# A change to a kernel

A Trainium2 kernel in Tile. Each change is traced through the code before it is run; then its result is given, and at the end why.

## The inputs

From the reference program:

~~~python
D_MODEL = 1024
BATCH = 1
SEQ = 512
DEPTH = 2
GRID_W = 64
CTX_LEN = 256
EPS = 1e-6
D_MIX = D_MODEL
A_WIDTH = D_MIX // 4
A_HEADS = 4
A_HEAD_DIM = A_WIDTH // A_HEADS
CHUNK = 128
B_WIDTH = D_MIX // 2
SSM_GROUP = 16
SSM_GROUPS = B_WIDTH // SSM_GROUP
SSM_STATE = 64
C_WIDTH = D_MIX - A_WIDTH - B_WIDTH
POOL_WINDOWS = (2, 4, 8, 16)
POOL_GROUP = C_WIDTH // len(POOL_WINDOWS)
D_IN = 2 * A_WIDTH + B_WIDTH + C_WIDTH
D_FF = ((-(-8 * D_MODEL // 3) + 255) // 256) * 256
kernel_name = "hybrid_gmlp_s5_pool_dit_prefix"
~~~

The reference program's inputs, by name, type and shape:

~~~text
x: float32 [1, 512, 1024]
c: float32 [1, 1024]
ctx: float32 [1, 256, 1024]
c_ctx: float32 [1024]
w_mod: float32 [2, 1024, 6144]
b_mod: float32 [2, 6144]
norm_mix_pre: float32 [2, 1024]
norm_mix_post: float32 [2, 1024]
norm_ffn_pre: float32 [2, 1024]
norm_ffn_post: float32 [2, 1024]
w_in: float32 [2, 1024, 1280]
w_out: float32 [2, 1024, 1024]
sgu_w: float32 [2, 4, 128, 128]
sgu_b: float32 [2, 4, 128]
ssm_lam_re: float32 [2, 2, 32, 64]
ssm_lam_im: float32 [2, 2, 32, 64]
ssm_log_dt: float32 [2, 2, 32]
ssm_b_re: float32 [2, 2, 32, 64, 16]
ssm_b_im: float32 [2, 2, 32, 64, 16]
ssm_c_re: float32 [2, 2, 32, 16, 64]
ssm_c_im: float32 [2, 2, 32, 16, 64]
ssm_d: float32 [2, 32, 16]
glu_w: float32 [2, 512, 512]
glu_b: float32 [2, 512]
pool_w: float32 [2, 4, 64, 64]
pool_scale: float32 [2, 256]
ffn_w_gate: float32 [2, 1024, 2816]
ffn_w_up: float32 [2, 1024, 2816]
ffn_w_down: float32 [2, 2816, 1024]
~~~

## The kernel

This version passes the check below.

~~~python
import math
from contextlib import ExitStack
from itertools import chain
import numpy as np
import concourse.bass as bass
import concourse.tile as tile
from concourse import mybir
from concourse._compat import with_exitstack
F32 = mybir.dt.float32
F32R = mybir.dt.float32r
AF = mybir.ActivationFunctionType
ALU = mybir.AluOpType
D = 1024
SEQ = 512
CTX = 256
DEPTH = 2
D_IN = 1280
D_FF = 2816
NF = D_FF // 128
G = 32
EPS = 1e-6
POOL_WINDOWS = (2, 4, 8, 16)
NCH = 96
NQ4 = 8
PRE_A = 6
FPB = 2
PI_DN = float(np.nextafter(np.float32(math.pi), np.float32(0)))
TWO_PI_1 = 6.28125
TWO_PI_2 = float(np.float32(np.round((2 * math.pi - TWO_PI_1) * 2.0 ** 21) / 2.0 ** 21))
TWO_PI_3 = float(np.float32(2 * math.pi - TWO_PI_1 - TWO_PI_2))
SIN_SCALE = float(np.nextafter(np.float32(2 * math.pi), np.float32(0)))
MAGIC = float(1.5 * 2 ** 23)
E32 = float(np.float32(math.e))
E_FIX = 1.0 - math.log(E32)
def host_consts():
    f = np.float32
    quarter = D // 4
    omega = (f(1.0) / (f(10000.0) ** (np.arange(quarter, dtype=f) / f(quarter)))).astype(f)
    r = np.arange(8, dtype=f)[:, None] * omega
    cc = np.arange(64, dtype=f)[:, None] * omega
    er = np.concatenate([np.sin(r), np.cos(r)], axis=-1).astype(f)
    ec = np.concatenate([np.sin(cc), np.cos(cc)], axis=-1).astype(f)
    ec = np.concatenate([ec, ec], axis=0)
    def win(n, w):
        t = np.arange(n)
        lo = np.clip(t - w // 2, 0, n)
        hi = np.clip(t - w // 2 + w, 0, n)
        m = np.zeros((n, n), np.float64)
        for i in range(n):
            m[i, lo[i]:hi[i]] = 1.0 / (hi[i] - lo[i])
        return m - np.eye(n)
    pl = np.zeros((128, 4, 128), f)
    pc = np.zeros((2, 128, 4, 256), f)
    for i, w in enumerate(POOL_WINDOWS):
        m = win(64, w).T
        pl[:64, i, :64] = m
        pl[64:, i, 64:] = m
        m = win(CTX, w).T
        pc[0, :, i, :] = m[:128]
        pc[1, :, i, :] = m[128:]
    dm = np.zeros((128, 16), f)
    par = np.zeros((128, 2), f)
    for p in range(128):
        dm[p, p % 16] = 1.0
        par[p, (p // 16) % 2] = 1.0
    m01 = np.ones((128, NCH), f)
    m01[:, 0] = 0.0
    jj = np.broadcast_to(np.arange(NCH, dtype=f), (128, NCH)).copy()
    return {"k_er": er, "k_ec": ec, "k_pl": pl, "k_pc": pc, "k_dm": dm, "k_par": par, "k_m01": m01, "k_j": jj,
            "k_id": np.eye(128, dtype=f)}
@with_exitstack
def tile_backbone(ctx, tc, A, out, dbg=None):
    nc = tc.nc
    V, S, GP, PE = nc.vector, nc.scalar, nc.gpsimd, nc.tensor
    dma = nc.sync.dma_start
    dmap = nc.gpsimd.dma_start
    PS = bass.MemoryType.PSUM
    cst = ctx.enter_context(tc.tile_pool(name="cst", bufs=1))
    big = ctx.enter_context(tc.tile_pool(name="big", bufs=5))
    wp = ctx.enter_context(tc.tile_pool(name="wp", bufs=2))
    q4p = ctx.enter_context(tc.tile_pool(name="q4p", bufs=NQ4))
    sp = ctx.enter_context(tc.tile_pool(name="sp", bufs=1))
    pp = ctx.enter_context(tc.tile_pool(name="pp", bufs=4, space=PS))
    dr = ctx.enter_context(tc.tile_pool(name="dr", bufs=1, space=bass.MemoryType.DRAM))
    cnt = [0]
    def nm(s):
        cnt[0] += 1
        return f"{s}_{cnt[0]}"
    def q4(shape, dt=F32, s="q4"):
        return q4p.tile(shape, dt, tag="q4", name=nm(s))
    def f4(shape, s):
        return q4p.tile(shape, F32, tag="f4", name=nm(s), bufs=2)
    def bigt(shape, dt, s="big"):
        return big.tile(shape, dt, tag="big", name=nm(s))
    def acc():
        return pp.tile([128, 512], F32, tag="acc", bufs=3, name=nm("acc"))
    def aux():
        return pp.tile([128, 512], F32, tag="aux", bufs=2, name=nm("aux"))
    def prt():
        return pp.tile([128, 512], F32, tag="pr", bufs=2, name=nm("pr"))
    def six(n):
        return (acc, aux, prt)[(0, 0, 0, 1, 1, 2)[n]]()
    def mdt():
        return pp.tile([128, 512], F32, tag="md", bufs=1, name=nm("md"))
    def dump(key, ap):
        if dbg is not None and key in dbg:
            dma(dbg[key], ap)
    def split(raw, hi, lo):
        S.copy(hi, raw)
        V.tensor_sub(lo, raw, hi)
    def wblock(src, shape):
        raw = wp.tile(shape, F32, tag="raw", name=nm("raw"), bufs=2)
        dma(raw, src)
        hi = wp.tile(shape, F32R, tag="whi", name=nm("whi"), bufs=2)
        lo = wp.tile(shape, F32R, tag="wlo", name=nm("wlo"), bufs=2)
        split(raw, hi, lo)
        return hi, lo
    def mm3(ps, lhi, llo, rhi, rlo, start, stop):
        PE.matmul(ps, lhi, rhi, start=start, stop=False, skip_group_check=True)
        PE.matmul(ps, lhi, rlo, start=False, stop=False, skip_group_check=True)
        PE.matmul(ps, llo, rhi, start=False, stop=stop, skip_group_check=True)
    def mm(ps, lhsT, rhs, start=True, stop=True, **k):
        PE.matmul(ps, lhsT, rhs, start=start, stop=stop, skip_group_check=True, **k)
    def bc(ap, shape):
        return ap.to_broadcast(shape)
    ident = cst.tile([128, 128], F32, name="ident")
    dma(ident, A["k_id"])
    rows = q4([16, 128], s="crows")
    dma(rows[0:8], A["c"].rearrange("b (k p) -> (b k) p", p=128))
    dma(rows[8:16], A["c_ctx"].rearrange("(k p) -> k p", p=128))
    dmask = cst.tile([128, 16], F32, name="dmask")
    par01 = cst.tile([128, 2], F32, name="par01")
    mask01 = cst.tile([128, 1, NCH], F32, name="mask01")
    mhalf = cst.tile([128, 1], F32, name="mhalf")
    V.memset(mhalf, -0.5)
    hpi = cst.tile([128, 1], F32, name="hpi")
    V.memset(hpi, 0.5 * math.pi)
    jrow = cst.tile([128, 1, NCH], F32, name="jrow")
    e_col = cst.tile([128, 1], F32, name="e_col")
    V.memset(e_col, E32)
    csil = cst.tile([128, 8, 32], F32, name="csil")
    V.memset(csil, 0.0)
    ps = aux()
    PE.transpose(ps[:, :16], rows, ident[:16, :16])
    S.activation(csil[:, :, 0], ps[:, 0:8], AF.Silu)
    S.activation(csil[:, :, 1], ps[:, 8:16], AF.Silu)
    vecT = cst.tile([128, 60], F32, name="vecT")
    cols = [cst.tile([128, 4, 2, 8], F32, name=f"cols{l}") for l in range(DEPTH)]
    def rsq(ss, n, scale):
        t = sp.tile([128, 4], F32, tag="rs1", name=nm("rs1"), bufs=4)
        r = sp.tile([128, 4], F32, tag="rs2", name=nm("rs2"), bufs=8)
        GP.tensor_scalar(t[:, :n], ss, scale, EPS, op0=ALU.mult, op1=ALU.add)
        GP.tensor_tensor(r[:, :n], t[:, :n], bc(mhalf, [128, n]), op=ALU.pow)
        return r
    def mod_rows(l, m, res):
        def tg(k):
            if l == 0 and m < 2 and k % 5 < 3:
                return dict(tag="raw", bufs=2)
            return dict(tag="rawm", bufs=2)
        ps = mdt()
        bm = wp.tile([1, 1024], F32, name=nm("bm"), **tg(4))
        dma(bm, A["b_mod"][l:l + 1, m * 1024:(m + 1) * 1024])
        for j in range(4):
            mm(ps[32 * j:32 * j + 32, :256], bc(ident[0:1, 0:1], [1, 32]),
               bm[:, 256 * j:256 * j + 256], start=True, stop=False, tile_position=(0, 32 * j))
        for k in range(8):
            raw = wp.tile([128, 1024], F32, name=nm("wm"), **tg(k))
            dma(raw, A["w_mod"][l, k * 128:(k + 1) * 128, m * 1024:(m + 1) * 1024])
            for j in range(4):
                mm(ps[32 * j:32 * j + 32, :256], csil[:, k, :], raw[:, 256 * j:256 * j + 256],
                   start=False, stop=k == 7, tile_position=(0, 32 * j))
            if k % 2 == 1:
                yield
        M = sp.tile([128, 256], F32, tag="M", name=nm("M"), bufs=1)
        S.copy(M, ps[:, :256])
        res.append(M)
    osel = cst.tile([128, 64], F32, name="osel")
    V.memset(osel, 0.0)
    V.memset(osel[:, 31:32], 1.0)
    def mod_rows_v(l, m, res, lanes):
        accs = [q4([128, 1024], s="macc") for _ in range(lanes)]
        for k in range(8):
            raw = wp.tile([128, 1024], F32, name=nm("wm"), tag="rawm", bufs=2)
            dma(raw, A["w_mod"][l, k * 128:(k + 1) * 128, m * 1024:(m + 1) * 1024])
            for r in range(lanes):
                c_ = csil[:, k, r:r + 1]
                if k == 0:
                    V.tensor_scalar(accs[r], raw, c_, None, op0=ALU.mult)
                else:
                    V.scalar_tensor_tensor(accs[r], raw, c_, accs[r], op0=ALU.mult, op1=ALU.add)
            yield
        bm = wp.tile([1, 1024], F32, name=nm("bm"), tag="rawm", bufs=2)
        dma(bm, A["b_mod"][l:l + 1, m * 1024:(m + 1) * 1024])
        ps = mdt()
        for j in range(4):
            c_ = slice(256 * j, 256 * j + 256)
            mm(ps[32 * j:32 * j + 32, :256], bc(ident[0:1, 0:1], [1, 32]), bm[:, c_], start=True, stop=False,
               tile_position=(0, 32 * j))
        for r in range(lanes):
            for j in range(4):
                mm(ps[32 * j:32 * j + 32, :256], osel[:, 31 - r:63 - r], accs[r][:, 256 * j:256 * j + 256],
                   start=False, stop=r == lanes - 1, tile_position=(0, 32 * j))
        M = sp.tile([128, 256], F32, tag="M", name=nm("M"), bufs=1)
        S.copy(M, ps[:, :256])
        res.append(M)
    def mod_cols(l, m, q, npcol, lanes=None):
        res = []
        yield from mod_rows(l, m, res) if lanes is None else mod_rows_v(l, m, res, lanes)
        M = res[0]
        ps = mdt()
        for h in range(2):
            PE.transpose(ps[:, 128 * h:128 * h + 128], M[:, 128 * h:128 * h + 128], ident)
        pv = ps[:, :256].rearrange("p (h j r) -> p h j r", h=2, j=4)
        for r in range(2):
            o = cols[l][:, q, r, :].rearrange("p (j h) -> p h j", h=2)
            if npcol is None:
                V.tensor_copy(o, pv[:, :, :, r])
            else:
                V.scalar_tensor_tensor(o, pv[:, :, :, r], 1.0,
                                       vecT[:, npcol:npcol + 8].rearrange("p (j h) -> p h j", h=2),
                                       op0=ALU.add, op1=ALU.mult)
        yield
    gd = {}
    def mod_G(l, m, lanes=None):
        res = []
        yield from mod_rows(l, m, res) if lanes is None else mod_rows_v(l, m, res, lanes)
        g_ = dr.tile([2, 4, 256], F32, name=nm("gd"))
        for r in range(2):
            dmap(g_[r], res[0][r:128:32, :])
        gd[l, m] = g_
        yield
    def load_G(l, m, lanes):
        nb = q4([128, 1024], s="nb")
        w = A["norm_mix_post" if m == 2 else "norm_ffn_post"]
        dma(nb, w[l:l + 1, :].to_broadcast([128, 1024]))
        Gs = {}
        for r in lanes:
            Gs[r] = q4([128, 1024], s="G")
            dma(Gs[r], gd[l, m][r:r + 1].rearrange("r j c -> r (j c)").to_broadcast([128, 1024]))
            V.tensor_mul(Gs[r], Gs[r], nb)
        return Gs
    def drain(g):
        for _ in g:
            pass
    def sumsq(x, junk):
        ss = sp.tile([128, 4], F32, tag="ss", name=nm("ss"), bufs=8)
        S.activation(junk, x, AF.Square, accum_out=ss[:, 0:1])
        return ss[:, 0:1]
    def norm_tile(x, xn=None):
        if xn is None:
            xn = q4([128, 1024], s="xn")
        ss = sumsq(x, xn)
        r = rsq(ss, 1, 1.0 / D)
        V.tensor_scalar(xn, x, r[:, 0:1], None, op0=ALU.mult)
        return xn
    def to_hT(l, sub, pr, xns, hhi, hlo):
        lane = 1 if pr == 0 else 0
        for k2 in range(4):
            ps = aux()
            for kk in range(2):
                for i in range(2):
                    k = 2 * k2 + kk
                    PE.transpose(ps[:, 256 * kk + 128 * i:256 * kk + 128 * i + 128],
                                 xns[i][:, 128 * k:128 * k + 128], ident)
            for kk in range(2):
                k = 2 * k2 + kk
                h32 = sp.tile([128, 256], F32, tag="h32", name=nm("h32"), bufs=2)
                S.activation(h32, ps[:, 256 * kk:256 * kk + 256], AF.Identity,
                             scale=cols[l][:, 2 * sub, lane, k:k + 1],
                             bias=cols[l][:, 2 * sub + 1, lane, k:k + 1])
                o = (slice(None), k, slice(256 * pr, 256 * pr + 256))
                V.tensor_copy(hhi[o], h32)
                V.tensor_sub(hlo[o], h32, hhi[o])
    xd = {}
    ssm = {}
    def ssm_params():
        n = [0]
        def st(s=None):
            n[0] += 1
            return sp.tile([128, 64], F32, tag=f"pr{n[0]}", name=nm("pr"))
        ldt = sp.tile([128, 4], F32, tag="ldt", name="ldt")
        dma(ldt[:, 0:1], A["ssm_log_dt"].rearrange("l k (g o) -> (l k g) o", o=1))
        raw = q4([128, 8, 64], s="praw")
        lre, lim = raw[:, 0], raw[:, 1]
        dma(lre, A["ssm_lam_re"].rearrange("l k g p -> (l k g) p"))
        dma(lim, A["ssm_lam_im"].rearrange("l k g p -> (l k g) p"))
        yield
        W = q4([128, 14, 64], s="pwork")
        R = q4([128, 6, 64], s="pres")
        def expo(o, x, fix):
            n_ = x.shape[1]
            GP.tensor_tensor(o, bc(e_col, [128, n_]), x, op=ALU.pow)
            V.tensor_scalar(fix, x, E_FIX, 1.0, op0=ALU.mult, op1=ALU.add)
            V.tensor_mul(o, o, fix)
        dt, x0, fx = ldt[:, 1:2], ldt[:, 2:3], ldt[:, 3:4]
        V.tensor_scalar(x0, ldt[:, 0:1], -87.0, None, op0=ALU.max)
        expo(dt, x0, fx)
        V.tensor_scalar(x0, ldt[:, 0:1], -87.0, None, op0=ALU.is_ge)
        V.tensor_mul(dt, dt, x0)
        a, th, k, r = W[:, 0], W[:, 1], W[:, 2], W[:, 3]
        V.tensor_scalar(a, lre, dt, None, op0=ALU.mult)
        V.tensor_scalar(th, lim, dt, None, op0=ALU.mult)
        V.tensor_scalar(k, th, 1.0 / (2 * math.pi), MAGIC, op0=ALU.mult, op1=ALU.add)
        V.tensor_scalar(k, k, MAGIC, None, op0=ALU.subtract)
        V.scalar_tensor_tensor(r, k, -TWO_PI_1, th, op0=ALU.mult, op1=ALU.add)
        V.scalar_tensor_tensor(r, k, -TWO_PI_2, r, op0=ALU.mult, op1=ALU.add)
        V.scalar_tensor_tensor(r, k, -TWO_PI_3, r, op0=ALU.mult, op1=ALU.add)
        V.tensor_scalar(r, r, -PI_DN, PI_DN, op0=ALU.max, op1=ALU.min)
        sr, cr, ea, tn = W[:, 12], W[:, 13], R[:, 5], R[:, 4]
        V.tensor_scalar(tn, r, 8.0 / (2 * math.pi), None, op0=ALU.mult)
        V.tensor_scalar(k, tn, MAGIC, None, op0=ALU.add)
        V.tensor_scalar(k, k, MAGIC, None, op0=ALU.subtract)
        V.tensor_sub(tn, tn, k)
        sh, E1, t = W[:, 4], W[:, 5], W[:, 6]
        S.activation(sr, r, AF.Sin)
        S.activation(sh, r, AF.Sin, scale=0.5)
        V.tensor_mul(sh, sh, sh)
        V.tensor_scalar(cr, sh, -2.0, 1.0, op0=ALU.mult, op1=ALU.add)
        V.tensor_scalar(t, a, -87.0, None, op0=ALU.max)
        expo(E1, t, W[:, 7])
        V.tensor_scalar(E1, E1, 1.0, None, op0=ALU.subtract)
        h, u = W[:, 8], W[:, 9]
        V.tensor_scalar(h, a, 0.1, 1.0, op0=ALU.mult, op1=ALU.add)
        for m in range(9, 1, -1):
            V.scalar_tensor_tensor(u, a, 1.0 / m, h, op0=ALU.mult, op1=ALU.mult)
            V.tensor_scalar(h, u, 1.0, None, op0=ALU.add)
        V.tensor_mul(h, h, a)
        V.tensor_mul(u, a, a)
        V.tensor_scalar(u, u, 0.25, None, op0=ALU.is_lt)
        V.tensor_sub(h, h, E1)
        V.tensor_mul(h, h, u)
        V.tensor_add(E1, E1, h)
        V.tensor_scalar(ea, E1, 1.0, None, op0=ALU.add)
        l1r, l1i, qr, qi = R[:, 0], R[:, 1], R[:, 2], R[:, 3]
        V.tensor_mul(l1r, ea, cr)
        V.tensor_mul(l1i, ea, sr)
        m1r = W[:, 10]
        V.tensor_mul(m1r, E1, cr)
        V.scalar_tensor_tensor(m1r, sh, -2.0, m1r, op0=ALU.mult, op1=ALU.add)
        inv, t2 = W[:, 11], W[:, 3]
        V.tensor_mul(inv, lre, lre)
        V.tensor_mul(t2, lim, lim)
        V.tensor_add(inv, inv, t2)
        V.reciprocal(inv, inv)
        V.tensor_mul(t, m1r, lre)
        V.tensor_mul(t2, l1i, lim)
        V.tensor_add(t, t, t2)
        V.tensor_mul(qr, t, inv)
        V.tensor_mul(t, l1i, lre)
        V.tensor_mul(t2, m1r, lim)
        V.tensor_sub(t, t, t2)
        V.tensor_mul(qi, t, inv)
        PT = cst.tile([128, 6, 2, G], F32, name="PT")
        for b0, b1 in ((0, 4), (4, 6)):
            ps = aux()
            for i in range(b0, b1):
                dup = q4p.tile([128, 2, 64], F32, tag="dup", name=nm("dup"), bufs=2)
                V.tensor_copy(dup, R[:, i:i + 1, :].to_broadcast([128, 2, 64]))
                PE.transpose(ps[:, 128 * (i - b0):128 * (i - b0) + 128],
                             dup.rearrange("p a b -> p (a b)"), ident)
            pv = ps[:, :128 * (b1 - b0)].rearrange("p (i l k g) -> p i l k g", l=2, k=2, g=G)
            for kd in range(2):
                for l in range(2):
                    V.tensor_copy(PT[64 * kd:64 * kd + 64, b0:b1, l, :],
                                  pv[64 * kd:64 * kd + 64, :, l, kd, :])
        lam = {1: (PT[:, 0], PT[:, 1])}
        PW = cst.tile([128, 7, 2, G], F32, name="PW")
        tt = W[:, 0:4].rearrange("p (a l) (g) -> p a l g", a=2)[:, :, :, 0:G]
        def csq(o, a_):
            V.tensor_mul(tt[:, 0], a_[0], a_[0])
            V.tensor_mul(tt[:, 1], a_[1], a_[1])
            V.tensor_mul(o[1], a_[0], a_[1])
            V.tensor_sub(o[0], tt[:, 0], tt[:, 1])
            V.tensor_add(o[1], o[1], o[1])
        lam[2] = (PW[:, 0], PW[:, 1])
        lam[4] = (PW[:, 2], PW[:, 3])
        csq(lam[2], lam[1])
        csq(lam[4], lam[2])
        lamc = {}
        for i, m in enumerate((1, 2, 4)):
            V.tensor_scalar(PW[:, 4 + i], lam[m][1], -1.0, None, op0=ALU.mult)
            lamc[m] = (lam[m][0], PW[:, 4 + i])
        ssm["lamc"] = lamc
        r8 = PT[:, 5]
        for _ in range(3):
            V.tensor_mul(r8, r8, r8)
        ssm["lam"], ssm["q"], ssm["turn"], ssm["r8"] = lam, (PT[:, 2], PT[:, 3]), PT[:, 4], r8
        yield
    def cmul(eng, o, a_, b_, t1, t2):
        eng.tensor_tensor(t1, a_[0], b_[0], op=ALU.mult)
        eng.tensor_tensor(t2, a_[1], b_[1], op=ALU.mult)
        eng.tensor_tensor(o[0], t1, t2, op=ALU.subtract)
        eng.tensor_tensor(t1, a_[0], b_[1], op=ALU.mult)
        eng.tensor_tensor(t2, a_[1], b_[0], op=ALU.mult)
        eng.tensor_tensor(o[1], t1, t2, op=ALU.add)
    Ed, Fd, Kd, Td = {}, {}, {}, {}
    def prep_load(l):
        Br, Cr = q4([128, 2, 512], s="Br"), q4([128, 2, 4, 2, 64], s="Cr")
        for i, s_ in enumerate(("re", "im")):
            for k in range(2):
                dma(Br[64 * k:64 * k + 64, i].rearrange("p (g h) -> p g h", h=16),
                    A[f"ssm_b_{s_}"][l, k].rearrange("g p h -> p g h"))
                dma(Cr[:, i, :, k, :], A[f"ssm_c_{s_}"][l, k].rearrange("(b g) h p -> (g h) b p", b=4))
        return Br, Cr
    def ssm_prep(l, Br, Cr, bufs=None):
        lam, lamc = ssm["lam"], ssm["lamc"]
        tmp = q4([128, 2, 8, 64], s="tmp")
        bb = q4([128, 2, 512], s="bb")
        Cc = q4([128, 2, 512], s="Cc")
        v16 = lambda ap: ap.rearrange("p (g h) -> p g h", h=16)
        q_ = [bc(p[:, l][:, :, None], [128, G, 16]) for p in ssm["q"]]
        tf = tmp.rearrange("p a g c -> p a (g c)")
        cmul(V, (v16(bb[:, 0]), v16(bb[:, 1])), (v16(Br[:, 0]), v16(Br[:, 1])), q_,
             v16(tf[:, 0]), v16(tf[:, 1]))
        for i in range(2):
            ps = prt()
            for blk in range(4):
                PE.transpose(ps[:, 128 * blk:128 * blk + 128], Cr[:, i, blk].rearrange("p k q -> p (k q)"), ident)
            S.activation(Cc[:, i], ps, AF.Copy, scale=(1.0, -1.0)[i])
        yield
        def tmps(n):
            return tmp[:, 0, :, :n], tmp[:, 1, :, :n]
        def sl(T, a_, b_):
            return [t[:, :, a_:b_, :].rearrange("p g m h -> p g (m h)") for t in T]
        def flat(t):
            return t.rearrange("p g m h -> p (g m h)")
        def buf(n, s_):
            if bufs is None:
                return q4([128, 8, 8, 16], s=s_)
            return bufs[:, n].rearrange("p (g m h) -> p g m h", g=8, m=8)
        for blk in range(4):
            gs = slice(8 * blk, 8 * blk + 8)
            bbar = [v16(bb[:, i])[:, gs] for i in range(2)]
            Cb = [v16(Cc[:, i])[:, gs] for i in range(2)]
            def par(pair, n):
                return [bc(p[:, l, gs][:, :, None], [128, 8, n]) for p in pair]
            X = [buf(i, "X") for i in range(2)]
            for i in range(2):
                S.copy(X[i][:, :, 0, :], bbar[i])
            cmul(V, sl(X, 1, 2), bbar, par(lam[1], 16), *tmps(16))
            cmul(V, sl(X, 2, 4), sl(X, 0, 2), par(lam[2], 32), *tmps(32))
            yield
            cmul(V, sl(X, 4, 8), sl(X, 0, 4), par(lam[4], 64), *tmps(64))
            yield
            XF = [buf(2 + i, "XF") for i in range(2)]
            for i in range(2):
                S.copy(XF[i][0:64], X[i][0:64, :, ::-1, :])
            for hb in range(2):
                Et = q4([128, 2, 512], s="Et")
                for k, T in ((0, XF), (1, X)):
                    rows = slice(64 * k, 64 * k + 64)
                    ps = prt()
                    for i in range(2):
                        for gg in range(4):
                            o = 64 * (2 * gg + i)
                            PE.transpose(ps[:, o:o + 64],
                                         T[i][rows, 4 * hb + gg].rearrange("p m h -> p (m h)"),
                                         ident[rows, rows])
                    S.copy(Et[:, k], ps)
                E_ = dr.tile([128, 1024], F32, name=nm("Ed"))
                Ed[l, 2 * blk + hb] = E_
                dmap(E_, Et.rearrange("p k c -> p (k c)"))
            yield
            Y = [buf(4 + i, "Y") for i in range(2)]
            cmul(V, sl(Y, 0, 1), Cb, par(lamc[1], 16), *tmps(16))
            cmul(V, sl(Y, 1, 2), sl(Y, 0, 1), par(lamc[1], 16), *tmps(16))
            cmul(V, sl(Y, 2, 4), sl(Y, 0, 2), par(lamc[2], 32), *tmps(32))
            yield
            cmul(V, sl(Y, 4, 8), sl(Y, 0, 4), par(lamc[4], 64), *tmps(64))
            F_ = dr.tile([128, 2, 1024], F32, name=nm("Fd"))
            Fd[l, blk] = F_
            for i in range(2):
                S.copy(XF[i][64:128], Y[i][64:128, :, ::-1, :])
                if bufs is None:
                    dmap(F_[0:64, i], flat(Y[i][0:64]))
                    dmap(F_[64:128, i], flat(XF[i][64:128]))
            if bufs is not None:
                dmap(F_[0:64], bufs[0:64, 4:6])
                dmap(F_[64:128], bufs[64:128, 2:4])
            yield
            kl = q4([128, 2, 240], s="klag")
            for half in range(2):
                ps = prt()
                n = (128, 112)[half]
                pv = ps[:, :2 * n].rearrange("p (g c) -> p g c", g=2)
                for j in range(4):
                    jr = slice(32 * j, 32 * j + 32)
                    g2 = slice(2 * j, 2 * j + 2)
                    for i in range(2):
                        c0 = 128 * blk + 32 * j
                        lh = bb[:, i, c0:c0 + 32]
                        if half == 0:
                            mm(pv[jr, :, 0:16], lh, Cb[i][:, g2, :], start=i == 0, stop=False,
                               tile_position=(0, 32 * j))
                            mm(pv[jr, :, 16:128], lh[0:64],
                               Y[i][0:64, g2, 0:7, :].rearrange("p g m h -> p g (m h)"),
                               start=False, stop=i == 1, tile_position=(0, 32 * j))
                        else:
                            mm(pv[jr], lh[64:128], XF[i][64:128, g2, 1:8, :].rearrange("p g m h -> p g (m h)"),
                               start=i == 0, stop=i == 1, tile_position=(64, 32 * j))
                o = slice(112, 240) if half == 0 else slice(0, 112)
                S.activation(kl[:, 0, o], pv[:, 0], AF.Copy, scale=par01[:, 0:1])
                V.scalar_tensor_tensor(kl[:, 1, o], pv[:, 1], par01[:, 1:2], kl[:, 0, o], op0=ALU.mult, op1=ALU.add)
            dcol = 52 + 4 * l + blk
            V.scalar_tensor_tensor(kl[:, 1, 112:128], dmask, vecT[:, dcol:dcol + 1], kl[:, 1, 112:128],
                                   op0=ALU.mult, op1=ALU.add)
            K_ = dr.tile([8, 16, 240], F32, name=nm("Kd"))
            Kd[l, blk] = K_
            dmap(K_.rearrange("g h x -> (g h) x"), kl[:, 1])
            yield
            for hb in range(2):
                Tt = q4([128, 2, 4, NCH], s="Tt")
                g4 = slice(8 * blk + 4 * hb, 8 * blk + 4 * hb + 4)
                f1 = tmp.rearrange("p a g c -> p (a g c)")[:, 0:4 * NCH].rearrange("p (g c) -> p g c", g=4)
                V.tensor_tensor(Tt[:, 1], bc(jrow, [128, 4, NCH]),
                                bc(ssm["turn"][:, l, g4][:, :, None], [128, 4, NCH]), op=ALU.mult)
                V.tensor_scalar(f1, Tt[:, 1], MAGIC, None, op0=ALU.add)
                V.tensor_scalar(f1, f1, MAGIC, None, op0=ALU.subtract)
                V.tensor_sub(f1, Tt[:, 1], f1)
                S.activation(Tt[:, 0], f1, AF.Abs)
                S.activation(Tt[:, 1], f1, AF.Sin, scale=SIN_SCALE)
                S.activation(Tt[:, 0], Tt[:, 0], AF.Sin, scale=-SIN_SCALE, bias=hpi)
                T_ = dr.tile([128, 2 * 4 * NCH], F32, name=nm("Td"))
                Td[l, 2 * blk + hb] = T_
                dmap(T_, Tt.rearrange("p i g c -> p (i g c)"))
            yield
    def load_small(l):
        sm = q4([128, 6, 128], s="sm")
        wsT, pbd = sm[:, 0:4], sm[:, 4:6]
        raw = q4([128, 4, 128], s="sgu")
        dma(raw, A["sgu_w"][l].rearrange("h p q -> p h q"))
        ps = aux()
        for h in range(4):
            PE.transpose(ps[:, 128 * h:128 * h + 128], raw[:, h], ident)
        S.copy(wsT.rearrange("p h q -> p (h q)"), ps)
        V.memset(pbd, 0.0)
        for w in range(4):
            o = 64 * (w % 2)
            dma(pbd[o:o + 64, w // 2, o:o + 64], A["pool_w"][l, w])
        return wsT, pbd
    def mix_A(l, ps, i, wsT, mac, uv):
        vn, a_ = uv[:, 256:512], uv[:, 0:256]
        S.activation(uv, ps, AF.Gelu_apprx_tanh)
        bst = sp.tile([128, 4, 6], F32, tag="bst", name=nm("bst"), bufs=2)
        bag = sp.tile([128, 4, 2], F32, tag="bag", name=nm("bag"), bufs=2)
        for h in range(4):
            V.bn_stats(bst[:, h], uv[:, 256 + 64 * h:256 + 64 * h + 64])
            V.bn_aggr(bag[:, h], bst[:, h])
        r = rsq(bag[:, :, 1], 4, 1.0)
        for h in range(4):
            V.tensor_scalar(vn[:, 64 * h:64 * h + 64], uv[:, 256 + 64 * h:256 + 64 * h + 64],
                            bag[:, h, 0:1], r[:, h:h + 1], op0=ALU.subtract, op1=ALU.mult)
        ps2 = prt()
        for h in range(4):
            mm(ps2[:, 64 * h:64 * h + 64], wsT[:, h], vn[:, 64 * h:64 * h + 64])
        for h in range(4):
            V.scalar_tensor_tensor(a_[:, 64 * h:64 * h + 64], ps2[:, 64 * h:64 * h + 64],
                                   vecT[:, 44 + 4 * l + h:45 + 4 * l + h], uv[:, 64 * h:64 * h + 64],
                                   op0=ALU.add, op1=ALU.mult)
        ps3 = prt()
        for j in range(2):
            PE.transpose(ps3[:, 128 * j:128 * j + 128], a_[:, 128 * j:128 * j + 128], ident)
        pv = ps3[:, :256].rearrange("p (j t) -> p j t", j=2)
        o = slice(128 * i, 128 * i + 128)
        S.copy(mac[:, 0, 0:2, o], pv)
        V.tensor_sub(mac[:, 1, 0:2, o], pv, mac[:, 0, 0:2, o])
    def pool_tail(l, m, n, o, pbd, mac):
        ps = prt()
        for pr in range(2):
            mm(ps[:, n * pr:n * pr + n], pbd[:, pr], m[:, n * pr:n * pr + n])
        for pr in range(2):
            sc = vecT[:, 40 + 2 * l + pr:41 + 2 * l + pr]
            p_ = ps[:, n * pr:n * pr + n]
            S.activation(mac[:, 0, 2 + pr, o], p_, AF.Identity, scale=sc)
            V.scalar_tensor_tensor(mac[:, 1, 2 + pr, o], p_, sc, mac[:, 0, 2 + pr, o],
                                   op0=ALU.mult, op1=ALU.subtract)
    def mix_C_lat(l, pz, i, pbd, mac, poolL, q):
        S.copy(q[:, 0:256], pz)
        ps = prt()
        for w in range(4):
            mm(ps[64 * (w % 2):64 * (w % 2) + 64, 128 * (w // 2):128 * (w // 2) + 128],
               q[:, 64 * w:64 * w + 64], poolL[:, w], tile_position=(0, 64 * (w % 2)))
        S.copy(q[:, 256:512], ps[:, :256])
        pool_tail(l, q[:, 256:512], 128, slice(128 * i, 128 * i + 128), pbd, mac)
    def mix_C_ctx(l, pzs, pbd, mac):
        q = f4([128, 1024], "cmixc")
        ps = prt()
        for kb in range(2):
            S.copy(q[:, 256 * kb:256 * kb + 256], pzs[kb])
            pc = f4([128, 4, 256], "pc")
            dma(pc, A["k_pc"][kb])
            for w in range(4):
                mm(ps[64 * (w % 2):64 * (w % 2) + 64, 256 * (w // 2):256 * (w // 2) + 256],
                   q[:, 256 * kb + 64 * w:256 * kb + 64 * w + 64], pc[:, w],
                   start=kb == 0 and w < 2, stop=kb == 1, tile_position=(0, 64 * (w % 2)))
        S.copy(q[:, 512:1024], ps)
        pool_tail(l, q[:, 512:1024], 256, slice(0, 256), pbd, mac)
    def ssm_UV(l, bt, zs):
        blk, hb = bt // 2, bt % 2
        Et = q4([128, 2, 4, 2, 64], s="E")
        dma(Et.rearrange("p k g i q -> p (k g i q)"), Ed[l, bt])
        tab = q4([128, 2, 4, NCH], s="tab")
        dma(tab.rearrange("p i g c -> p (i g c)"), Td[l, bt])
        U = zs["U"][:, blk, 4 * hb:4 * hb + 4]
        Ur = zs["Ur"]
        S.copy(Ur[:, :, 0:32], U[:, :, 31::-1])
        S.copy(Ur[:, :, 32:96], U[:, :, 95:31:-1])
        Vp = []
        for i in range(2):
            ps = aux()
            vv = ps[:, :4 * NCH].rearrange("p (g c) -> p g c", g=4)
            for g in range(4):
                mm(vv[0:64, g], Et[:, 0, g, i], U[:, g], tile_position=(0, 0))
                mm(vv[64:128, g], Et[:, 1, g, i], Ur[:, g], tile_position=(0, 64))
            Vp.append(vv)
        return U, Vp, tab
    def ssm_FT(l, bt, Tw):
        blk, hb = bt // 2, bt % 2
        Ft = q4([128, 2, 4, 128], s="F")
        dma(Ft.rearrange("p i g c -> p i (g c)"), Fd[l, blk][:, :, 512 * hb:512 * hb + 512])
        if hb == 0:
            T_ = q4([128, 8, 128], s="T")
            for s in range(8):
                dma(T_[16 * s:16 * s + 16], Kd[l, blk][:, :, 16 * (7 - s):16 * (7 - s) + 128]
                    .rearrange("g h c -> h g c"))
            Tw[0] = T_
        return Ft, Tw[0]
    def ssm_rot(l, bt, st, wk):
        U, Vp, tab = st
        co, si = tab[:, 0], tab[:, 1]
        t1, t2, Wr, Wi, dec = wk[:5]
        r8 = ssm["r8"][:, l, 4 * bt:4 * bt + 4]
        GP.tensor_tensor(dec, bc(mask01, [128, 4, NCH]), bc(r8[:, :, None], [128, 4, NCH]), op=ALU.mult)
        V.tensor_mul(t1, co, Vp[0])
        V.tensor_mul(t2, si, Vp[1])
        V.tensor_add(Wr, t1, t2)
        V.tensor_mul(t1, co, Vp[1])
        V.tensor_mul(t2, si, Vp[0])
        V.tensor_sub(Wi, t1, t2)
        fl = lambda ap: ap.rearrange("p g c -> p (g c)")
        V.tensor_tensor_scan(fl(Wr), fl(dec), fl(Wr), 0.0, op0=ALU.mult, op1=ALU.add)
        V.tensor_tensor_scan(fl(Wi), fl(dec), fl(Wi), 0.0, op0=ALU.mult, op1=ALU.add)
        Sr, Si = wk[5 + 2 * (bt % 2):7 + 2 * (bt % 2)]
        for s_ in (Sr, Si):
            GP.memset(s_[0:64, :, 0:1], 0.0)
            GP.memset(s_[64:128, :, 31:32], 0.0)
        def put(f, s_):
            f(t1, t1, t2)
            S.copy(s_[0:64, :, 1:96], t1[0:64, :, 0:95])
            S.copy(s_[64:128, :, 95:31:-1], t1[64:128, :, 31:95])
            S.copy(s_[64:128, :, 30::-1], t1[64:128, :, 0:31])
        V.tensor_mul(t1, co, Wr)
        V.tensor_mul(t2, si, Wi)
        put(V.tensor_sub, Sr)
        V.tensor_mul(Wr, si, Wr)
        V.tensor_mul(t2, co, Wi)
        t1 = Wr
        put(V.tensor_add, Si)
        return Sr, Si
    def ssm_y(l, bt, U, FT, SS, yq):
        Ft, T_ = FT
        Sr, Si = SS
        ps = prt()
        pv = ps.rearrange("p (g t h) -> p g t h", g=4, t=8)
        for g in range(4):
            o = ps[:96, 128 * g:128 * g + 128]
            mm(o, U[:, g], T_[:, 4 * (bt % 2) + g], start=True, stop=False)
            mm(o, Sr[:, g], Ft[:, 0, g], start=False, stop=False)
            mm(o, Si[:, g], Ft[:, 1, g], start=False, stop=True)
        S.activation(yq[:96, :, 4 * (bt % 2):4 * (bt % 2) + 4, :].rearrange("p t g h -> p g t h"),
                     pv[:96], AF.Gelu_apprx_tanh)
    def ssm_gT(q, yq, gT):
        for hf in range(2):
            ps = prt()
            pv = ps[:, :4 * NCH].rearrange("p (t c) -> p t c", t=4)
            for tt in range(4):
                PE.transpose(pv[:, tt], yq[:96, 4 * hf + tt].rearrange("p g h -> p (g h)"), ident[:96, :96])
            oh = gT[:, 0, q, :].rearrange("p (c t) -> p t c", t=8)[:, 4 * hf:4 * hf + 4]
            ol = gT[:, 1, q, :].rearrange("p (c t) -> p t c", t=8)[:, 4 * hf:4 * hf + 4]
            S.copy(oh, pv)
            V.tensor_sub(ol, pv, oh)
    bg = []
    def bgstep(n, hp=None):
        while bg and n > 0:
            try:
                if hp:
                    with tc.high_priority(offset=hp):
                        next(bg[0])
                else:
                    next(bg[0])
                n -= 1
            except StopIteration:
                bg.pop(0)
    def mixing(l, hhi, hlo, small, filler):
        lat_only = l == DEPTH - 1
        tiles = range(2, 6) if lat_only else range(6)
        nt = len(tiles)
        w_in = A["w_in"][l].rearrange("(k p) c -> p k c", p=128)
        zslot = bigt([128, 6144], F32, "zslot")
        zt = zslot[:, 0:3072].rearrange("p (m c) -> p m c", m=4)
        zv = zt.rearrange("p m (s c) -> p m s c", s=8)
        wk = [zslot[:, 3072 + 384 * i:3456 + 384 * i].rearrange("p (g c) -> p g c", g=4) for i in range(8)]
        Sx = sp.tile([128, 2, 4, NCH], F32, tag="Sx", name=nm("Sx"), bufs=1)
        zs = {"U": zt.rearrange("p m (g c) -> p m g c", g=8), "Ur": wk[7]}
        wk = wk[:7] + [Sx[:, 0], Sx[:, 1]]
        for m in range(4):
            hi, lo = wblock(w_in[:, :, 512 + 128 * m:640 + 128 * m], [128, 8, 128])
            for o, n in ((0, 512), (512, 256)) if lat_only else ((0, 256), (256, 512)):
                ps = acc() if n == 512 else aux()
                for k in range(8):
                    mm3(ps[:, :n], hi[:, k], lo[:, k], hhi[:, k, o:o + n], hlo[:, k, o:o + n], k == 0, k == 7)
                S.copy(zv[:, m, :, o // 8:(o + n) // 8], ps[:, :n].rearrange("p (c s) -> p s c", s=8))
            zd = dr.tile([8, 16, 8, NCH], F32, name=nm("zd"))
            dma(zd.rearrange("g h s c -> (g h) (s c)"), zt[:, m])
            for s in range(8):
                dma(zs["U"][16 * s:16 * s + 16, m], zd[:, :, s, :].rearrange("g h c -> h g c"))
            bgstep(2)
        mac = bigt([128, 2, 4, 768], F32R, "mac")
        wsT, pbd = small
        def fill_A(rnd):
            pss = {i: acc() for i in rnd}
            for k in range(0, 8, 2):
                hi, lo = wblock(w_in[:, k:k + 2, 0:512], [128, 2, 512])
                for kk in range(2):
                    for i in rnd:
                        o = slice(128 * i, 128 * i + 128)
                        mm3(pss[i], hhi[:, k + kk, o], hlo[:, k + kk, o], hi[:, kk], lo[:, kk],
                            k + kk == 0, k + kk == 7)
                yield
            for n, i in enumerate(rnd):
                if n % 2 == 0:
                    ast = f4([128, 2, 512], "ast")
                mix_A(l, pss[i], i, wsT, mac, ast[:, n % 2])
                if n % 2 == 1:
                    yield
            yield
        def fill_C():
            bk = {}
            for n, i in enumerate(tiles):
                if n % 2 == 0:
                    ps = acc()
                bk[i] = ps[:, 256 * (n % 2):256 * (n % 2) + 256]
            for k in range(0, 8, 4):
                hi, lo = wblock(w_in[:, k:k + 4, 1024:1280], [128, 4, 256])
                for kk in range(4):
                    for i in tiles:
                        o = slice(128 * i, 128 * i + 128)
                        mm3(bk[i], hhi[:, k + kk, o], hlo[:, k + kk, o], hi[:, kk], lo[:, kk],
                            k + kk == 0 and i % 2 == 0, k + kk == 7)
                    if kk % 2 == 1:
                        yield
            if not lat_only:
                mix_C_ctx(l, [bk[0], bk[1]], pbd, mac)
                yield
            poolL = f4([128, 4, 128], "poolL")
            dma(poolL, A["k_pl"])
            for i in range(2, 6):
                if i % 2 == 0:
                    cst_ = f4([128, 2, 512], "cmix")
                mix_C_lat(l, bk[i], i, pbd, mac, poolL, cst_[:, i % 2])
            yield
        def fills():
            if lat_only:
                yield from fill_A((2, 3))
                yield from fill_A((4, 5))
            else:
                yield from fill_A(range(3))
                yield from fill_A(range(3, 6))
            yield from fill_C()
        fl = fills()
        if not lat_only:
            for _ in range(PRE_A):
                next(fl)
                bgstep(2)
            bgstep(100)
        Tw = [None]
        gT = None
        st = ssm_UV(l, 0, zs)
        FT = ssm_FT(l, 0, Tw)
        yqs, Us, SS = {}, {0: st[0]}, {}
        def y_of(bt):
            if bt % 2 == 0:
                yqs[bt // 2] = q4([128, 8, 8, 16], s="yq")
            ssm_y(l, bt, Us[bt], FT, SS[bt], yqs[bt // 2])
        for bt in range(8):
            SS[bt] = ssm_rot(l, bt, st, wk)
            if bt < 7:
                st = ssm_UV(l, bt + 1, zs)
                Us[bt + 1] = st[0]
            if bt == 2:
                gT = bigt([128, 2, 4, 768], F32R, "gT")
            if bt >= 1:
                if bt % 2 == 1 and bt > 1:
                    ssm_gT(bt // 2 - 1, yqs[bt // 2 - 1], gT)
                y_of(bt - 1)
                FT = ssm_FT(l, bt, Tw)
            for _ in range(FPB):
                next(fl, None)
            filler(bt)
        y_of(7)
        ssm_gT(3, yqs[3], gT)
        for _ in fl:
            pass
        mb = bigt([128, 2, 4, 768], F32R, "mb")
        tok0 = 256 if lat_only else 0
        nh = (768 - tok0) // 2
        glu = A["glu_w"][l].rearrange("(k p) c -> p k c", p=128)
        for mh in range(2):
            hi, lo = wblock(glu[:, :, 256 * mh:256 * mh + 256], [128, 4, 256])
            for mm_ in range(2):
                m = 2 * mh + mm_
                for h in range(2):
                    o = slice(tok0 + nh * h, tok0 + nh * h + nh)
                    ps = acc()
                    for k in range(4):
                        c_ = slice(128 * mm_, 128 * mm_ + 128)
                        mm3(ps[:, :nh], hi[:, k, c_], lo[:, k, c_], gT[:, 0, k, o], gT[:, 1, k, o],
                            k == 0, k == 3)
                    sg = q4([128, 2, 512], s="sg")
                    S.activation(sg[:, 0, :nh], ps[:, :nh], AF.Sigmoid,
                                 bias=vecT[:, 32 + 4 * l + m:33 + 4 * l + m])
                    V.tensor_add(sg[:, 1, :nh], gT[:, 0, m, o], gT[:, 1, m, o])
                    V.tensor_mul(sg[:, 0, :nh], sg[:, 0, :nh], sg[:, 1, :nh])
                    S.copy(mb[:, 0, m, o], sg[:, 0, :nh])
                    V.tensor_sub(mb[:, 1, m, o], sg[:, 0, :nh], mb[:, 0, m, o])
        if dbg is not None and f"mac{l}" in dbg:
            for a_ in range(2):
                dma(dbg[f"mac{l}"][:, a_, :, tok0:], mac[:, a_, :, tok0:].bitcast(F32))
                dma(dbg[f"mb{l}"][:, a_, :, tok0:], mb[:, a_, :, tok0:].bitcast(F32))
        return mac, mb
    def residual(xt, halves, Gt, dst=None):
        ss = sp.tile([128, 4], F32, tag="ss", name=nm("ss"), bufs=8)
        t = q4([128, 1024], s="xn")
        for h in range(2):
            S.activation(t[:, 512 * h:512 * h + 512], halves[h], AF.Square, accum_out=ss[:, h:h + 1])
        V.tensor_add(ss[:, 2:3], ss[:, 0:1], ss[:, 1:2])
        r = rsq(ss[:, 2:3], 1, 1.0 / D)
        for h in range(2):
            c_ = slice(512 * h, 512 * h + 512)
            V.scalar_tensor_tensor(t[:, c_], halves[h], r[:, 0:1], Gt[:, c_], op0=ALU.mult, op1=ALU.mult)
        V.tensor_add(xt, xt, t)
        return t
    def out_proj(l, mac, mb, Gs):
        lat_only = l == DEPTH - 1
        tiles = list(range(2, 6)) if lat_only else list(range(6))
        w_out = A["w_out"][l].rearrange("(k p) c -> p k c", p=128)
        src = [(mac, 0), (mac, 1), (mb, 0), (mb, 1), (mb, 2), (mb, 3), (mac, 2), (mac, 3)]
        h2 = [bigt([128, 8, 768], F32R, "h2") for _ in range(2)]
        def run(rnd, h, pss):
            for k in range(0, 8, 2):
                hi, lo = wblock(w_out[:, k:k + 2, 512 * h:512 * h + 512], [128, 2, 512])
                for kk in range(2):
                    t_, c_ = src[k + kk]
                    for i in rnd:
                        o = slice(128 * i, 128 * i + 128)
                        mm3(pss[i], t_[:, 0, c_, o], t_[:, 1, c_, o], hi[:, kk], lo[:, kk],
                            k + kk == 0, k + kk == 7)
        pss = {i: six(n) for n, i in enumerate(tiles)}
        run(tiles, 0, pss)
        m0 = {}
        mt = bigt([128, 6, 512], F32, "m0")
        for n, i in enumerate(tiles):
            m0[i] = mt[:, n]
            S.copy(m0[i], pss[i])
        half = len(tiles) // 2
        xns = {}
        for rnd in (tiles[:half], tiles[half:]):
            pss = {i: acc() for i in rnd}
            run(rnd, 1, pss)
            for i in rnd:
                xt = q4([128, 1024], s="xt")
                dma(xt, xd[i])
                t = residual(xt, (m0[i], pss[i]), Gs[1 if i < 2 else 0])
                xo = dr.tile([128, 1024], F32, name=nm("xd"))
                dmap(xo, xt)
                xd[i] = xo
                xns[i] = norm_tile(xt, t)
                if i % 2 == 1:
                    to_hT(l, 1, i // 2, (xns[i - 1], xns[i]), *h2)
        return h2
    def ffn(l, h2, filler):
        lat_only = l == DEPTH - 1
        tiles = list(range(2, 6)) if lat_only else list(range(6))
        nt = len(tiles)
        tok0 = 256 if lat_only else 0
        parts = [(0, 8), (8, 8), (16, 6)]
        wg = A["ffn_w_gate"][l].rearrange("(k p) c -> p k c", p=128)
        wu = A["ffn_w_up"][l].rearrange("(k p) c -> p k c", p=128)
        wd = A["ffn_w_down"][l].rearrange("(f p) c -> p f c", p=128)
        act = [bigt([128, 8, 768], F32R, "act") for _ in range(2)]
        mt = bigt([128, 6, 1024], F32, "m")
        for pi, (f0, nf) in enumerate(parts):
            for f in range(f0, f0 + nf):
                fl = f - f0
                if not lat_only:
                    pieces = [(0, 512), (512, 256)]
                else:
                    pieces = [(256, 256), (512, 256)] if f < 2 else [(256, 512)]
                ghi, glo = wblock(wg[:, :, 128 * f:128 * f + 128], [128, 8, 128])
                uhi, ulo = wblock(wu[:, :, 128 * f:128 * f + 128], [128, 8, 128])
                pg = [acc() for _ in pieces]
                pu = [acc() for _ in pieces]
                for whi, wlo, pb in ((ghi, glo, pg), (uhi, ulo, pu)):
                    for (o, n), ps in zip(pieces, pb):
                        for k in range(8):
                            mm3(ps[:, :n], whi[:, k], wlo[:, k], h2[0][:, k, o:o + n], h2[1][:, k, o:o + n],
                                k == 0, k == 7)
                for (o, n), p1, p2 in zip(pieces, pg, pu):
                    sg = q4([128, 512], s="fsg")
                    S.activation(sg[:, :n], p1[:, :n], AF.Silu)
                    V.tensor_mul(sg[:, :n], sg[:, :n], p2[:, :n])
                    S.copy(act[0][:, fl, o:o + n], sg[:, :n])
                    V.tensor_sub(act[1][:, fl, o:o + n], sg[:, :n], act[0][:, fl, o:o + n])
                filler(f)
            last = pi == 2
            def run(rnd, h, pss):
                for f in range(0, nf, 2):
                    hi, lo = wblock(wd[:, f0 + f:f0 + f + 2, 512 * h:512 * h + 512], [128, 2, 512])
                    for ff in range(2):
                        for i in rnd:
                            o = slice(128 * i, 128 * i + 128)
                            mm3(pss[i], act[0][:, f + ff, o], act[1][:, f + ff, o], hi[:, ff], lo[:, ff],
                                f + ff == 0, f + ff == nf - 1)
            def add(i, h, ps):
                d = mt[:, i, 512 * h:512 * h + 512]
                if pi == 0:
                    S.copy(d, ps)
                else:
                    V.tensor_add(d, d, ps)
            rounds = [(tiles, 0), (tiles, 1)]
            if last:
                rounds = [(tiles, 0), (tiles[:nt // 2], 1), (tiles[nt // 2:], 1)]
                Gs = load_G(l, 5, (0,) if lat_only else (0, 1))
            for rnd, h in rounds:
                pss = {i: six(n) for n, i in enumerate(rnd)}
                run(rnd, h, pss)
                for i in rnd:
                    add(i, h, pss[i])
                    if last and h == 1:
                        xt = q4([128, 1024], s="xt")
                        dma(xt, xd[i])
                        t = residual(xt, (mt[:, i, 0:512], mt[:, i, 512:1024]), Gs[1 if i < 2 else 0])
                        if lat_only:
                            dma(out[0, 128 * (i - 2):128 * (i - 2) + 128, :], xt)
                            continue
                        xo = dr.tile([128, 1024], F32, name=nm("xd"))
                        dmap(xo, xt)
                        xd[i] = xo
                        dump(f"x1_{i}", xt)
                        xnn[i] = norm_tile(xt, t)
                        if i == 1:
                            hnext.extend(bigt([128, 8, 768], F32R, "h") for _ in range(2))
                        if i % 2 == 1:
                            to_hT(l + 1, 0, i // 2, (xnn[i - 1], xnn[i]), *hnext)
    xnn = {}
    hnext = []
    xall = bigt([128, 6, 1024], F32, "xall")
    params = ssm_params()
    next(params)
    ers = [q4([128, 2, 512], s="er") for _ in range(2)]
    ect = q4([128, 512], s="ect")
    for h in range(2):
        for r_ in range(4 * h, 4 * h + 4):
            dma(ers[h][64 * (r_ % 2):64 * (r_ % 2) + 64, r_ // 2 % 2],
                A["k_er"][r_:r_ + 1].to_broadcast([64, 512]))
        if h == 0:
            dma(ect, A["k_ec"])
        dma(xall[:, 2 + 2 * h:4 + 2 * h], A["x"][0, 256 * h:256 * h + 256].rearrange("(t p) c -> p t c", p=128))
    BC0 = prep_load(0)
    dma(xall[:, 0:2], A["ctx"][0].rearrange("(t p) c -> p t c", p=128))
    next(params)
    for i in (2, 3, 4, 5, 0, 1):
        if i < 2:
            xd[i] = A["ctx"][0, 128 * i:128 * i + 128, :]
        else:
            t = i - 2
            V.tensor_add(xall[:, i, 0:512], xall[:, i, 0:512], ers[t // 2][:, t % 2])
            V.tensor_add(xall[:, i, 512:1024], xall[:, i, 512:1024], ect)
            xo = dr.tile([128, 1024], F32, name=nm("xd"))
            dmap(xo, xall[:, i])
            xd[i] = xo
        ss = sumsq(xall[:, i], q4([128, 1024], s="sq"))
        r = rsq(ss, 1, 1.0 / D)
        V.tensor_scalar(xall[:, i], xall[:, i], r[:, 0:1], None, op0=ALU.mult)
    bg.append(ssm_prep(0, *BC0, bufs=bigt([128, 6, 1024], F32, "pz")))
    bgstep(4)
    drain(mod_cols(0, 0, 1, None))
    vrow = q4([60, 128], s="vrow")
    for n_, r0, w in (("norm_mix_pre", 0, 16), ("norm_ffn_pre", 16, 16), ("glu_b", 32, 8),
                      ("pool_scale", 40, 4), ("sgu_b", 44, 8), ("ssm_d", 52, 8)):
        a_ = A[n_]
        if n_ == "sgu_b":
            s_ = a_.rearrange("l h q -> (l h) q")
        elif n_ == "ssm_d":
            s_ = a_.rearrange("l (b g) h -> (l b) (g h)", b=4)
        else:
            s_ = a_.rearrange("l (k p) -> (l k) p", p=128)
        dma(vrow[r0:r0 + w], s_)
    ps = aux()
    PE.transpose(ps[:, :60], vrow, ident[:60, :60])
    V.tensor_copy(vecT, ps[:, :60])
    dma(dmask, A["k_dm"])
    dma(par01, A["k_par"])
    dma(mask01, A["k_m01"][:, None, :])
    dma(jrow, A["k_j"][:, None, :])
    drain(mod_cols(0, 1, 0, 0))
    bgstep(2)
    small = load_small(0)
    hh = [bigt([128, 8, 768], F32R, "h") for _ in range(2)]
    for pr in range(3):
        to_hT(0, 0, pr, (xall[:, 2 * pr], xall[:, 2 * pr + 1]), *hh)
    bgstep(6)
    dump("hhi", hh[0].rearrange("p k t -> p (k t)").bitcast(F32))
    dump("hlo", hh[1].rearrange("p k t -> p (k t)").bitcast(F32))
    for l in range(DEPTH):
        lat_only = l == DEPTH - 1
        lanes = (0,) if lat_only else (0, 1)
        if l == 1:
            small = load_small(1)
        mods = [mod_cols(l, 3, 3, None), mod_cols(l, 4, 2, 16 + 8 * l), mod_G(l, 2)] if l == 0 else []
        def mfill(bt):
            if mods and bt in (1, 3, 5):
                drain(mods.pop(0))
        mac, mb = mixing(l, hh[0], hh[1], small, mfill)
        h2 = out_proj(l, mac, mb, load_G(l, 2, lanes))
        if l == 0:
            drain(mod_G(l, 5))
            bg.append(ssm_prep(1, *prep_load(1)))
            mq = chain(mod_cols(1, 0, 1, None, 2), mod_cols(1, 1, 0, 8, 2), mod_cols(1, 3, 3, None, 1),
                       mod_cols(1, 4, 2, 24, 1), mod_G(1, 2, 1), mod_G(1, 5, 1))
        def filler(f):
            if l == 0:
                if f >= 1:
                    bgstep(2)
                    for _ in range(3):
                        next(mq, None)
                if f == NF - 1:
                    bgstep(1000)
                    drain(mq)
        ffn(l, h2, filler)
        if l == 0:
            hh = hnext
_INS = ["x", "c", "ctx", "c_ctx", "w_mod", "b_mod", "norm_mix_pre", "norm_mix_post", "norm_ffn_pre",
        "norm_ffn_post", "w_in", "w_out", "sgu_w", "sgu_b", "ssm_lam_re", "ssm_lam_im", "ssm_log_dt",
        "ssm_b_re", "ssm_b_im", "ssm_c_re", "ssm_c_im", "ssm_d", "glu_w", "glu_b", "pool_w", "pool_scale",
        "ffn_w_gate", "ffn_w_up", "ffn_w_down"]
_OUTS = [((1, 512, 1024), "float32")]
def kernel(**inputs):
    import concourse.bacc as _bacc
    from concourse.bass_utils import run_bass_kernel_spmd as _run
    nc = _bacc.Bacc("TRN2", target_bir_lowering=False, num_devices=1)
    arrays, args = {}, {}
    named = {n: np.ascontiguousarray(inputs[n]) for n in _INS}
    named.update(host_consts())
    for name, a in named.items():
        arrays[f"in_{name}_dram"] = a
        args[name] = nc.dram_tensor(f"in_{name}_dram", a.shape, mybir.dt.from_np(a.dtype),
                                    kind="ExternalInput").ap()
    outs = []
    for i, (shape, dtype) in enumerate(_OUTS):
        dt = mybir.dt.from_np(np.dtype(dtype))
        outs.append(nc.dram_tensor(f"out_{i}_dram", shape, dt, kind="ExternalOutput").ap())
    with tile.TileContext(nc, schedule_with_timeline_sim=True) as tc:
        tile_backbone(tc, args, outs[0])
    r = _run(nc, [arrays], core_ids=[0])
    return r.results[0]["out_0_dram"]
~~~

## The check

Each version is built for the chip and then run in the instruction-level simulator with its race detector on. The run must end, and the outputs must be finite and agree with the reference within bounds. A version can fail by a data race, a semaphore race, a deadlock, NaN or inf, wrong values, a read of memory that it has not written, or a refusal by the build. The simulator fills memory that was never written with NaN and refuses most reads of bytes that still belong to an earlier tile. Tile gives a tile its slot at its first write; tiles of one tag take their slots in the order in which the code first writes them, while other ready work may be reordered; a deadlock over slots is found when the kernel is built. The race detector takes semaphore waits and drains, with what follows from them, as order. Queue order serves between TensorE's matmuls and transposes, except in the row-tile case below; on another engine it does not order a compute instruction's write after an earlier compute instruction's read, whatever the distance. It also counts as data races, when nothing orders them, two engines on one PSUM bank and 32-partition quadrant, reads included; two matmuls from different row tiles of one tiling mode into one bank and quadrant; and two Pool instructions in which different Q7 cores both read or both write the same 16 partitions, the cores being counted from each operand's start partition. A wait on an engine's compute instruction covers its earlier compute instructions. Most reads of SBUF or PSUM bytes last written under another tensor's name are refused, padding included.

## Change 1, to the kernel above

~~~diff
--- before.py
+++ after.py
@@ -21,7 +21,7 @@
 EPS = 1e-6
 POOL_WINDOWS = (2, 4, 8, 16)
 NCH = 96
-NQ4 = 8
+NQ4 = 7
 PRE_A = 6
 FPB = 2
 PI_DN = float(np.nextafter(np.float32(math.pi), np.float32(0)))
@@ -109,7 +109,7 @@
         S.copy(hi, raw)
         V.tensor_sub(lo, raw, hi)
     def wblock(src, shape):
-        raw = wp.tile(shape, F32, tag="raw", name=nm("raw"), bufs=2)
+        raw = wp.tile(shape, F32, tag="raw", name=nm("raw"), bufs=3)
         dma(raw, src)
         hi = wp.tile(shape, F32R, tag="whi", name=nm("whi"), bufs=2)
         lo = wp.tile(shape, F32R, tag="wlo", name=nm("wlo"), bufs=2)
@@ -155,7 +155,7 @@
     def mod_rows(l, m, res):
         def tg(k):
             if l == 0 and m < 2 and k % 5 < 3:
-                return dict(tag="raw", bufs=2)
+                return dict(tag="raw", bufs=3)
             return dict(tag="rawm", bufs=2)
         ps = mdt()
         bm = wp.tile([1, 1024], F32, name=nm("bm"), **tg(4))
~~~

### Trace

1. The hunks, in order.
   - `NQ4 = 7`: pool `q4p` is opened with `bufs=NQ4`, so tag `q4` falls from 8 slots to 7. Tags `f4` and `dup` keep their own `bufs=2`.
   - `wblock`: tag `raw` in `wp` goes from 2 slots to 3.
   - `mod_rows` / `tg`: the same tag `raw` goes from 2 to 3 there.

2. Space. The largest `q4` tiles are [128,1024] F32 and equals, 4096 B per partition. The `raw` tag's largest are [128,8,128] or [128,1024], also 4096 B. One 4096 B slot goes and one comes, so the SBUF sum does not move. Both users of tag `raw` now name 3, so they agree.

3. Does a third `raw` slot alter any dependence? Each `raw` is written by a DMA, read by `S.copy(hi, raw)` and `V.tensor_sub(lo, raw, hi)`, or by matmuls in `mod_rows`. More slots only loosen the waits. Nothing fails there.

4. Startup with 7 `q4` slots. In code order: `praw`, two `er`, `er`'s partner `ect`, `Br`, `Cr`, `pwork`, `pres`. That is 1+2+1+2+1+1 = 8 live; `crows` is gone after its transpose. Does `pres` block for ever? Its first write is `V.tensor_scalar(tn, r, ...)`. The readers of `ers[0]` are `V.tensor_add(xall[:, i, 0:512], ...)` for i = 2 and 3, which need only DMAs and no later `q4` tile. They are ready work that may run earlier and free a slot. The excess can be resolved by order.

5. `ssm_prep(0, ..., bufs=bigt(...))`. X, XF and Y live in the `pz` tile, so `q4` holds `tmp`, `bb`, `Cc`, plus one of `Et`, `klag`, `Tt`, and the small tile `sm`. About 5 or 6 are held, so 7 are enough.

6. The loop over `bt` in `mixing(0)`. At bt=2, after `ssm_rot` has finished with tab2: `sm`, `T`, `yq`, `F`, `E3`, `tab3` make 6. At bt=3: `sm`, `yq`, `F2`, `T2`, `E4`, `tab4` make 6 again. `out_proj` holds two `G`, and up to two `xt` and two `xn`: 6. All fit.

7. `ssm_prep(1, *prep_load(1))` during `ffn(0)` has `bufs=None`, so `buf` returns `q4([128, 8, 8, 16], s=s_)`. First block:
   - `tmp`: 1, still used by the Y `cmul` and by `f1` later.
   - `bb`: 2, read by the klag matmuls through `lh = bb[:, i, c0:c0 + 32]`.
   - `Cc`: 3, read through `Cb` by the Y `cmul`.
   - X[0], X[1]: 5.
   - XF[0], XF[1]: 7, first written by `S.copy(XF[i][0:64], ...)`, and written again at `XF[i][64:128]` from Y.
   - `Et`: 8, first written by `S.copy(Et[:, k], ps)`.
   `Br` ends with the first `cmul` and `Cr` with its transposes, so neither is counted.

8. Can any of the seven be released before `Et`'s first write, as in step 4?
   - `tmp`, `Cc` and `XF` have readers or writers that need Y. Y is tag `q4` and is first written after `Et`, so it cannot go ahead.
   - `bb` feeds klag matmuls that include Y in their group, also after Y.
   - X is read for `k, T` = (1, X) in both passes of `hb`. Could all of these transposes run before the first `Et` copy? Each takes a `prt()` tile, and tag `pr` has `bufs=2`. The ones for hb=0 fill both banks. The hb=1 pair needs a bank that only `S.copy(Et[:, k], ps)` frees. That copy is the one waiting for the slot.
   So X waits on `Et`, and `Et` waits on a slot. With 8 slots the eighth is there; with 7 the circle is closed.

9. Interleaved `macc` and `fsg` tiles add demand. With 8 slots they resolve because their chains (`V.scalar_tensor_tensor(accs[r], ...)`, the `osel` matmuls) finish without waiting on ssm_prep's `q4` tiles. They free nothing among the seven of step 7.

10. klag, for completeness: `tmp`, `bb`, `Cc`, two XF, two Y, `kl` make 8 in code order. The Y readers (half-0 matmuls and `dmap` among them) precede the first `kl` write, so Y can be freed and that place alone would survive. The `Et` place does not.

11. Weighing. The `raw` change is harmless and the space is unchanged. The `Et` circle in layer 1's preparation comes from data dependences, tag order and the two `pr` banks, so it holds on every schedule. The forecast is that the build finds a slot deadlock on tag `q4`.

Verdict before the run: it deadlocks (chance of passing: 3 in 100).

### Result

The version deadlocked.

~~~text
DeadlockException: Deadlock detected!
Tile wm_702_4744 (needed by I-4745, InstDMACopy from kernel.py::184) is waiting for a slot of tag 'rawm' of pool 'wp' (bufs=2); all of that tag's slots are held by wm_700_4736, wm_701_4740.
Tile pr_651_4339 (needed by I-4340, InstMatmult from kernel.py::456) is waiting for a slot of tag 'pr' of pool 'pp' (bufs=2); all of that tag's slots are held by pr_647_4316, pr_648_4326.
Tile Et_646_4315 (needed by I-4335, InstTensorCopy from kernel.py::459) is waiting for a slot of tag 'q4' of pool 'q4p' (bufs=7); all of that tag's slots are held by Cc_622_4134, XF_644_4311, XF_645_4312, X_625_4153, X_626_4154, bb_621_4133, tmp_620_4132.
Tile whi_682_4566 (needed by I-4568, InstTensorCopy from kernel.py::109) is waiting for a slot of tag 'whi' of pool 'wp' (bufs=2); all of that tag's slots are held by whi_661_4381, whi_679_4560.
Tile raw_720_4904 (needed by I-4905, InstDMACopy from kernel.py::113) is waiting for a slot of tag 'raw' of pool 'wp' (bufs=3); all of that tag's slots are held by raw_681_4564, raw_703_4748, raw_706_4754.
Tile acc_666_4388 (needed by I-4461, InstMatmult from kernel.py::119) is waiting for a slot of tag 'acc' of pool 'pp' (bufs=3); all of that tag's slots are held by acc_663_4385, acc_664_4386, acc_665_4387.
If the tiles on a line above must be live at the same time, raise bufs= for their tag or give some of them another tag.
  line 1063, in kernel: with tile.TileContext(nc, schedule_with_timeline_sim=True) as tc:
~~~

## Trying a fix

Steps 7 and 8 found this. The tag q4 line shows their seven holders, tmp_620 through XF_645, blocking Et_646; pr_647 and pr_648 are the two full banks behind which pr_651 waits. `NQ4 = 7` set it off. The repair must free both X tiles before Et's first write.

~~~diff
--- before.py
+++ after.py
@@ -446,7 +446,8 @@
             for i in range(2):
                 S.copy(XF[i][0:64], X[i][0:64, :, ::-1, :])
+                S.copy(XF[i][64:128], X[i][64:128])
             for hb in range(2):
                 Et = q4([128, 2, 512], s="Et")
-                for k, T in ((0, XF), (1, X)):
+                for k, T in ((0, XF), (1, XF)):
                     rows = slice(64 * k, 64 * k + 64)
                     ps = prt()
~~~

XF's upper half is idle until the reversed Y arrives, so it can carry X for the transposes. Et then meets tmp, bb, Cc and two XF: six with itself. The two Y make seven and drain before klag. The macc pairs drain without later q4 tiles. No space is added. The remaining risks are the later overwrite of XF, which Tile orders after the transposes, and an uncounted peak among the interleaved tiles. Chance of passing: 88 in 100.

The patched version passed the check.

The pass confirms that the cycle goes once X ends before `Et`; the patched version was not run on a chip. It cures the fault and keeps both counts. It adds two ScalarE copies per block, also in `ssm_prep(0, ...)`, and the k=1 transposes now wait for one. "must free both X tiles" is too strong: one freed X gives `Et` its slot. `Et` under tag `f4` is another place, untested.

## Why change 1 failed

The rule that decides the case builds on the check's own: tiles of one tag are first written in code order, so a holder whose remaining use needs the waiting tile itself (here X, through the two `pr` banks) or a later tile of that tag cannot make room for the waiting one. Before the change an eighth `q4` slot took `Et` while all seven others were held. The third `raw` slot plays no part in the cycle.

On a chip. The build stops while the instructions are being ordered, so no program exists and nothing reaches a chip.

The trace in hindsight. Steps 7 and 8 decided it, and both hold. The failing run also agrees with step 9 on `macc`: none of those tiles is among the holders. Step 4's reordering at startup is borne out too, since building got as far as layer 1's preparation. Step 10 called the klag place survivable with seven slots; the patched version keeps that place's tiles as they were and passes with seven.

To carry over. When a pool's slot count is cut, count the tiles live at every first write in each mode of a helper (here `bufs=None`). For each holder, ask whether its last use, a read or a later write, can run before that write, including through the slots of a second tag such as `pr`.
